# A change to a kernel

A Trainium2 kernel in Tile for eight cores. Each change is traced through the code before it is run; then its result is given, and at the end why.

## The inputs

From the reference program:

~~~python
D_MODEL = 2048
BATCH = 1
SEQ = 256
DEPTH = 2
GRID_W = 64
CTX_LEN = 256
N_MLA_HEADS = 8
Q_RANK = 512
KV_RANK = 256
QK_NOPE = 128
QK_ROPE = 64
V_HEAD = 128
QK_HEAD = QK_NOPE + QK_ROPE
ATTN_SCALE = QK_HEAD ** -0.5
MLA_IN = Q_RANK + KV_RANK + QK_ROPE
MLA_OUT = N_MLA_HEADS * V_HEAD
Q_BLOCK = 128
ROPE_AXIS = QK_ROPE // 2
ROPE_FREQS = ROPE_AXIS // 2
ROPE_THETA = 10000.0
POOL_WIDTH = D_MODEL // 2
POOL_WINDOWS = (2, 4, 8, 16)
POOL_GROUPS = len(POOL_WINDOWS)
POOL_GROUP = POOL_WIDTH // POOL_GROUPS
IN_WIDTH = MLA_IN + POOL_WIDTH
EVEN_MIX_WIDTH = MLA_OUT + POOL_WIDTH
FOURIER_GROUPS = 4
FOURIER_GROUP = D_MODEL // FOURIER_GROUPS
D_FF = 4 * D_MODEL
EPS = 1e-6
N_EVEN = (DEPTH + 1) // 2
N_ODD = DEPTH // 2
kernel_name = 'hybrid_mla_pool_fourier_dit'
_drawn_inputs = setup_float32
def setup_float32(seed: int = 0) -> dict:
    key = jax.random.key(0)
    ks = jax.random.split(key, 20)
    def nrm(k, shape, scale):
        return jax.random.normal(k, shape, jnp.float32) * scale
    return {
        'x': nrm(ks[0], (BATCH, SEQ, D_MODEL), 1.0),
        'c': nrm(ks[1], (BATCH, D_MODEL), 1.0),
        'ctx': nrm(ks[2], (BATCH, CTX_LEN, D_MODEL), 1.0),
        'c_ctx': nrm(ks[3], (D_MODEL,), 1.0),
        'w_mod': nrm(ks[4], (DEPTH, D_MODEL, 6 * D_MODEL), 0.5 * D_MODEL ** -0.5),
        'b_mod': nrm(ks[5], (DEPTH, 6 * D_MODEL), 0.02),
        'norm1': 1.0 + nrm(ks[6], (DEPTH, D_MODEL), 0.05),
        'norm2': 1.0 + nrm(ks[7], (DEPTH, D_MODEL), 0.05),
        'w_in': nrm(ks[8], (N_EVEN, D_MODEL, IN_WIDTH), D_MODEL ** -0.5),
        'q_norm': 1.0 + nrm(ks[9], (N_EVEN, Q_RANK), 0.05),
        'w_uq': nrm(ks[10], (N_EVEN, Q_RANK, N_MLA_HEADS * QK_HEAD), Q_RANK ** -0.5),
        'kv_norm': 1.0 + nrm(ks[11], (N_EVEN, KV_RANK), 0.05),
        'w_ukv': nrm(ks[12], (N_EVEN, KV_RANK, N_MLA_HEADS * (QK_NOPE + V_HEAD)), KV_RANK ** -0.5),
        'w_pool': nrm(ks[13], (N_EVEN, POOL_GROUPS, POOL_GROUP, POOL_GROUP), POOL_GROUP ** -0.5),
        'pool_scale': 1.0 + nrm(ks[14], (N_EVEN, POOL_WIDTH), 0.1),
        'w_out_even': nrm(ks[15], (N_EVEN, EVEN_MIX_WIDTH, D_MODEL), EVEN_MIX_WIDTH ** -0.5),
        'w_out_odd': nrm(ks[16], (N_ODD, D_MODEL, D_MODEL), D_MODEL ** -0.5),
        'w_mlp1': nrm(ks[17], (DEPTH, D_MODEL, D_FF), D_MODEL ** -0.5),
        'w_mlp2': nrm(ks[18], (DEPTH, D_FF, D_MODEL), D_FF ** -0.5),
        'final_norm': 1.0 + nrm(ks[19], (D_MODEL,), 0.05),
    }
def setup_float32(seed=0):
    import zlib
    import numpy as np
    out = dict(_drawn_inputs(seed))
    spreads = {}
    factors = {'ctx': 5.174,
     'norm1': 3.855,
     'q_norm': 8.0,
     'w_uq': 2.997,
     'kv_norm': 8.0,
     'pool_scale': 2.755,
     'norm2': 4.68}
    for name, (base, spread) in spreads.items():
        noise = np.random.default_rng([zlib.crc32(name.encode()), seed]).standard_normal(out[name].shape)
        drawn = base * np.exp(spread * noise) if base else spread * noise
        out[name] = __import__('jax').numpy.asarray(drawn.astype(out[name].dtype))
    for name, factor in factors.items():
        out[name] = (out[name] * factor).astype(out[name].dtype)
    return out
def setup_inputs():
    return {k: jnp.asarray(v).astype(jnp.bfloat16) for k, v in setup_float32(0).items()}
~~~

## The kernel

This version passes the check below. Parts that the changes do not touch are left out, as marked.

~~~python
import numpy as np
import concourse.bass as bass
import concourse.tile as tile
from concourse import mybir
BF = mybir.dt.bfloat16
F16 = mybir.dt.float16
U16 = mybir.dt.uint16
F32 = mybir.dt.float32
A = mybir.AluOpType
AF = mybir.ActivationFunctionType
AX = mybir.AxisListType
ALL8 = ("core_a", "core_b", "hbm")
GROUPS = [list(range(8))]
EPS = 1e-6
SCALE = 192.0 ** -0.5
def input_shard_spec():
    return {
# ... lines 18 to 24 left out
        "pool_scale": (None, ALL8),
# ... lines 26 to 28 left out
        "norm2": (None, ALL8),
        "final_norm": (ALL8,),
    }
def _tables():
    n = np.arange(256)
    row, col = n // 64, n % 64
    inv = 10000.0 ** (-2.0 * np.arange(16) / 32)
    ang = np.stack([row[:, None] * inv, col[:, None] * inv], 1)
# ... lines 37 to 46 left out
        else:
            src, s = a * 32 + f, 1.0
        ab[src, 128 + m] = ab[src, 192 + m] = s
    mt = np.zeros((8, 256, 256))
    for r in range(8):
        w = (2, 4, 8, 16)[r // 2]
        for t in range(256):
            lo, hi = max(0, t - w // 2), min(256, t + w // 2)
            mt[r, lo:hi, t] += 1.0 / (hi - lo)
            mt[r, t, t] -= 1.0
    k = np.arange(512)
    th = 2 * np.pi * (np.outer(k, k) % 512) / 512
    dft = np.stack([np.cos(th), np.sin(th)], 1) / np.sqrt(512.0)
    dft = dft.reshape(512, 2, 2, 256).transpose(2, 0, 1, 3).reshape(2, 512, 512)
    tn = 2 * np.pi * (np.outer(n, n) % 256) / 256
    dfs = np.stack([np.cos(tn), -np.sin(tn)], 0) / 16.0
    return cs_q, cs_k, ab, mt, dft, dfs
def kernel(tc, ins, outs):
    nc = tc.nc
    out = outs[0]
    mm, act, vec = nc.tensor.matmul, nc.scalar.activation, nc.vector
    cs_q, cs_k, ab, mt, dft, dfs = _tables()
    f16 = lambda v, nm: nc.inline_tensor(np.ascontiguousarray(v).astype(np.float16), name=nm)
    d_csq, d_csk, d_ab = f16(cs_q, "t_csq"), f16(cs_k, "t_csk"), f16(ab, "t_ab")
    d_mt, d_dft, d_dfs = f16(mt, "t_mt"), f16(dft, "t_dft"), f16(dfs, "t_dfs")
    d_id16 = f16(np.eye(128), "t_id16")
    d_id32 = nc.inline_tensor(np.eye(128, dtype=np.float32), name="t_id32")
    pid = nc.sync.partition_id()
    ld = nc.sync.dma_start
    lds = nc.scalar.dma_start
    blk = {}
    def open_block(*dsts):
        blk["cm"] = tc.collective(replica_groups=GROUPS, shared_outs=list(dsts), sems=len(dsts))
        blk["cc"] = blk["cm"].__enter__()
        blk["sems"] = list(blk["cc"].sems)
    def close_block():
        assert not blk["sems"]
        blk["cm"].__exit__(None, None, None)
    def exchange(dst, src, pat="R p c -> S p R c", **kw):
        cc, r = blk["cc"], blk["sems"].pop(0)
        inc = cc.remote_dma_broadcast_einops(dst, src, remote_sem=r, **(kw or {"repeat": pat}))
# ... lines 88 to 94 stand in the diff
    ):
        P_mm = lambda shape=(128, 512), dt=F32: psp.tile(list(shape), dt, name="mm", tag="mm", bufs=3)
        P_acc = lambda shape=(128, 512), dt=F32: psp.tile(list(shape), dt, name="acc", tag="acc", bufs=2)
        P_gv = lambda shape: psp.tile(list(shape), F32, name="gv", tag="gv", bufs=1)
        P_tp = lambda shape=(128, 512), dt=F32: psp.tile(list(shape), dt, name="tp", tag="tp", bufs=2)
        id32 = pp.tile([128, 128], F32, name="id32")
        id16 = pp.tile([128, 128], F16, name="id16")
        idb = pp.tile([128, 128], BF, name="idb")
        ones32 = pp.tile([128, 128], F32, name="ones32")
        ones16 = pp.tile([128, 128], F16, name="ones16")
        onesb = pp.tile([128, 8], BF, name="onesb")
        epst = pp.tile([128, 1], F32, name="epst")
        vec.memset(ones32[:], 1.0)
        vec.memset(ones16[:], 1.0)
        vec.memset(onesb[:], 1.0)
        vec.memset(epst[:], EPS)
        CC = pp.tile([128, 2, 2], BF, name="CC")
        lds(out=id16[:], in_=d_id16[:, :])
        lds(out=CC[:, 0, :], in_=ins["c"][0, :].rearrange("(p k) -> p k", p=128))
        lds(out=CC[:, 1, :], in_=ins["c_ctx"][:].rearrange("(p k) -> p k", p=128))
        vec.tensor_copy(idb[:], id16[:])
        SC = pp.tile([128, 2, 2], F16, name="SC")
        for s in range(2):
            act(SC[:, :, s], CC[:, s, :], AF.Silu)
# ... lines 119 to 128 stand in the diff
        X = [XB[:, i, :] for i in range(4)]
        def load_x(i):
            src = ins["x"][0] if i < 2 else ins["ctx"][0]
            for h in range(4):
# ... lines 133 to 142 stand in the diff
            for j in js:
                for q in range(4):
                    pair = []
                    for k in range(2):
                        w = wp.tile([128, 512], BF, name="wm", tag="wm", bufs=20)
                        ld(out=w[:], in_=wm[l][:, k, j * 2048 + q * 512:j * 2048 + q * 512 + 512])
                        pair.append(w)
                    ws.append((j, q, pair))
            return ws
        def mod_job(ws, js, ns):
            ps = P_gv((128, 8, len(js), 2, ns))
            todo = list(ws)
            def step(n):
                for _ in range(min(n, len(todo))):
                    j, q, pair = todo.pop(0)
                    for c in range(4):
                        for k in range(2):
# ... lines 160 to 170 stand in the diff
                vec.tensor_tensor(M[:, ji, :], M[:, ji, :], bias(j), A.add)
            return M
        def load_mlp(l):
            w1, w2 = [], []
            src = ins["w_mlp1"][l].rearrange("(c p) n -> p c n", p=128)
            for jp in range(4):
                w = wp.tile([128, 16, 256], BF, name=f"w1_{jp}", tag=f"w1_{jp}")
                for q in range(8):
                    ld(out=w[:, q * 2:q * 2 + 2, :], in_=src[:, q * 2:q * 2 + 2, jp * 256:(jp + 1) * 256])
                w1.append(w)
            src = ins["w_mlp2"][l].rearrange("(r j q) n -> q r j n", r=8, j=8)
            for p in range(4):
                w = wp.tile([128, 8, 2, 256], BF, name=f"w2_{p}", tag=f"w2_{p}")
                for R in range(8):
                    ld(out=w[:, R, :, :], in_=src[:, R, 2 * p:2 * p + 2, :])
                w2.append(w)
            return w1, w2
        wA = mod_load(0, [0, 1])
        load_x(0)
        load_x(1)
        WL = s1.tile([128, 16, 128], BF, name="WL")
        wi = ins["w_in"][0].rearrange("(c p) n -> p c n", p=128)
        for q in range(2):
            ld(out=WL[:, q * 8:q * 8 + 8, :], in_=wi[:, q * 8:q * 8 + 8, bass.ds(pid * 128, 128)])
        load_x(2)
        load_x(3)
        WP = s1.tile([128, 16, 256], BF, name="WP")
        for q in range(4):
            ld(out=WP[:, q * 4:q * 4 + 4, :], in_=wi[:, q * 4:q * 4 + 4, bass.ds((pid // 2) * 256 + 832, 256)])
        WUQ = s1.tile([128, 4, 192], BF, name="WUQ")
        ld(out=WUQ[:], in_=ins["w_uq"][0].rearrange("(c p) n -> p c n", p=128))
        WUK = s1.tile([128, 2, 256], BF, name="WUK")
        ld(out=WUK[:], in_=ins["w_ukv"][0].rearrange("(c p) n -> p c n", p=128))
        WPO = s1.tile([128, 2, 128], BF, name="WPO")
        ld(out=WPO[:], in_=ins["w_pool"][0, 0].rearrange("(c p) n -> p c n", p=128))
        MT = s1.tile([128, 2, 256], F16, name="MT")
        ld(out=MT[:], in_=d_mt[bass.ds(pid, 1), :, :].rearrange("r (c p) t -> p (r c) t", p=128))
        CSQ = s1.tile([128, 256], F16, name="CSQ")
        ld(out=CSQ[:], in_=d_csq[:, :])
        CSK = s1.tile([64, 512], F16, name="CSK")
        ld(out=CSK[:], in_=d_csk[:, :])
        AB = s1.tile([64, 256], F16, name="AB")
# ... lines 213 to 230 stand in the diff
            ld(out=WO[:, q * 2:q * 2 + 2, :], in_=ins["w_out_even"][0].rearrange("(c p) n -> p c n", p=128)[:, q * 2:q * 2 + 2, :])
        w1, w2 = load_mlp(0)
# ... lines 233 to 257 stand in the diff
        E1 = pp.tile([128, 64], F32, name="E1")
        vec.tensor_copy(E1[:], psA[:].rearrange("p r j b s -> p (r j b s)"))
        R1 = pp.tile([128, 8, 64], F32, name="R1")
# ... lines 261 to 268 stand in the diff
        vec.tensor_reduce(M1[:].rearrange("p r j b s -> p (r j b s)"), R1[:].rearrange("p q c -> p c q"), axis=AX.X, op=A.add)
        rb2 = lambda v: v.rearrange("p (r b) -> p r b", b=2)
        for s in range(2):
            vec.tensor_tensor(M1[:, :, 1, :, s], M1[:, :, 1, :, s], rb2(bsc1[:]), A.add)
            vec.tensor_tensor(M1[:, :, 1, :, s], M1[:, :, 1, :, s], rb2(V[:, 32:48]), A.mult)
            vec.tensor_tensor(M1[:, :, 0, :, s], M1[:, :, 0, :, s], rb2(V[:, 0:16]), A.add)
        RB = s1.tile([128, 8192], F16, name="RB", tag="XB")
        latR = RB[:, 0:4096].rearrange("p (s r c) -> p s r c", s=2, r=8)
        pyR = RB[:, 4096:6144].rearrange("p (r c) -> p r c", r=8)
        atR = RB[:, 6144:8192].rearrange("p (r c) -> p r c", r=8)
        XR = [pp.tile([128, 8, 258], BF, name=f"XR{b}") for b in range(2)]
        Sb = [pp.tile([128, 258], BF, name=f"S{b}") for b in range(2)]
        sR = [pp.tile([128, 8, 2], F32, name=f"sR{i}") for i in range(3)]
        Rmd0 = pp.tile([128, 8, 8], F32, name="Rmd0")
        Rmd1 = pp.tile([128, 8, 8], F32, name="Rmd1")
# ... lines 284 to 296 stand in the diff
                mm(psL[:], lhsT=WL[:, k, :], rhs=hsl, start=k == 0, stop=k == 15)
# ... lines 298 to 318 stand in the diff
            wv = WQ[:, c, 128:192].rearrange("p (a h f) -> p a h f", a=2, h=2)
            wr = WQ[:, c, 192:256].rearrange("p (a h f) -> p a h f", a=2, h=2)
            vec.tensor_scalar(wr[:, :, 0, :], wv[:, :, 1, :], -1.0, None, A.mult)
            vec.tensor_copy(wr[:, :, 1, :], wv[:, :, 0, :])
# ... lines 323 to 328 stand in the diff
        pld = s1.tile([128, 2, 256], F16, name="pld")
        for b in range(2):
            ps = P_mm((128, 256))
            for t in range(2):
                mm(ps[:], lhsT=pl[:, t, b * 128:(b + 1) * 128], rhs=MT[:, t, :], start=t == 0, stop=t == 1)
            vec.tensor_copy(pld[:, b, :], ps[:])
        pyS = s1.tile([128, 256], F16, name="pyS")
        ps = P_mm((128, 256))
        for b in range(2):
# ... lines 338 to 423 stand in the diff
        atS = s1.tile([128, 256], F16, name="atS")
        vec.tensor_copy(atS[:], pso[:])
        gather(atR, atS[:])
        def prep_send(xT, g, a, sh, nm, shs=1.0):
            ax = pp.tile([128, 2, 256], F32, name="ax" + nm, tag="ax", bufs=1)
            ag = pp.tile([128, 2], F32, name="ag" + nm)
            vec.tensor_tensor(ag[:], a, g, A.mult)
            for b in range(2):
                act(ax[:, b, :], xT[:, b, :], AF.Copy, scale=a[:, b:b + 1])
                vec.memset(Sb[b][:, 257:258], 0.0)
                vec.tensor_scalar(Sb[b][:, 256:257], sh[:, b:b + 1], shs, None, A.mult)
            return ax, ag
        def send_half(b, ps, ax, ag, scale_t=None, XR=XR):
            if scale_t is None:
                vec.scalar_tensor_tensor(Sb[b][:, 0:256], ps[:], ag[:, b:b + 1], ax[:, b, :], A.mult, A.add)
            else:
                t = pp.tile([128, 256], F32, name="tx", tag="tx", bufs=2)
                vec.scalar_tensor_tensor(t[:], ps[:], ag[:, b:b + 1], scale_t[:], A.mult, A.mult)
                vec.tensor_tensor(Sb[b][:, 0:256], t[:], ax[:, b, :], A.add)
            gather(XR[b][:], Sb[b][:])
        def send_stats(xT, nm, sR):
            sq = pp.tile([128, 2, 256], BF, name="sq", tag="sq", bufs=1)
            for b in range(2):
                act(sq[:, b, :], xT[:, b, :], AF.Square)
            ps = P_tp((128, 2))
            for t in range(2):
                for b in range(2):
                    mm(ps[:, t:t + 1], lhsT=sq[:, b, t * 128:(t + 1) * 128], rhs=onesb[:, 0:1], start=b == 0, stop=b == 1)
# ... lines 452 to 457 stand in the diff
            r = pp.tile([128, 2], F32, name="r" + nm)
# ... lines 459 to 464 stand in the diff
            for k in range(8):
                mm(psO[b][:], lhsT=WO[:, 8 + k, b * 128:(b + 1) * 128], rhs=pyR[:, k, :], start=k == 0, stop=False)
        for b in range(2):
            ps = psO[b]
            for k in range(8):
# ... lines 470 to 476 stand in the diff
        s2 = s2cm.__enter__()
        def bcast(v, nm, rows=None):
            d = s2.tile([128, 2, 128], F32, name="bd", tag="bd", bufs=2)
            ps = P_tp((128, 2, 128))
            for t in range(2):
                vec.tensor_scalar(d[:, t, :], id32[:], v[:, t:t + 1], None, A.mult)
                mm(ps[:, t, :], lhsT=ones32[:], rhs=d[:, t, :], start=True, stop=True)
            o = pp.tile([128, 256], F32, name=nm)
            nc.scalar.copy(o[:], ps[:].rearrange("p t c -> p (t c)"))
            return o
        def mlp1(w1, invr, AR, XR, fill=()):
            for p in range(4):
                aS = s2.tile([128, 2, 256], BF, name="aS", tag="aS", bufs=2)
                psj = [P_mm((128, 257)) for jj in range(2)]
                blocks = [(0, 0), (1, 0), (0, 1), (1, 1)] if p == 0 else [(0, 0), (0, 1), (1, 0), (1, 1)]
                for jj, b in blocks:
                    ps = psj[jj]
                    for R in range(8):
                        mm(ps[:], lhsT=w1[p][:, 2 * R + b, jj * 128:(jj + 1) * 128], rhs=XR[b][:, R, 0:257],
                           start=(b == 0 and R == 0), stop=(b == 1 and R == 7))
                    if b == 1:
                        t = s2.tile([128, 256], F32, name="tz", tag="tz", bufs=2)
                        vec.scalar_tensor_tensor(t[:], invr[:], ps[:, 256:257], ps[:, 0:256], A.mult, A.add)
                        vec.scalar_tensor_tensor(aS[:, jj, :], t[:], 0.0, t[:], A.max, A.mult)
                gather(AR[p][:], aS[:].rearrange("p a t -> p (a t)"))
                if p < len(fill):
                    fill[p]()
        invr1 = bcast(st1, "invr1")
        psC, stepC = mod_job(wC, [1, 0], 1)
        AR = [s2.tile([128, 8, 512], BF, name=f"AR{p}") for p in range(4)]
        open_block(*[ar[:] for ar in AR], Rmd1a[:])
        mlp1(w1, invr1, AR, XR, [lambda: None, lambda: stepC(2), lambda: stepC(4), lambda: stepC(2)])
# ... lines 509 to 515 stand in the diff
        open_block(XR[0][:], XR[1][:], sR[1][:], Rmd1[:], fR[:], XS[0][:], XS[1][:], sR[2][:])
# ... lines 517 to 523 stand in the diff
            psY = P_acc((128, 256))
            for p in range(4):
                for R in range(8):
                    for jj in range(2):
                        mm(psY[:], lhsT=w2[p][:, R, jj, b * 128:(b + 1) * 128], rhs=AR[p][:, R, jj * 256:(jj + 1) * 256],
                           start=(p == 0 and R == 0 and jj == 0), stop=(p == 3 and R == 7 and jj == 1))
                if b == 0 or p < 2:
                    stepD(3)
# ... lines 532 to 538 stand in the diff
        DS = s2.tile([128, 2, 2, 256], F16, name="DS")
        for s in range(2):
            ld(out=DS[:, s, :, :], in_=d_dfs[s].rearrange("(c p) k -> p c k", p=128))
        WOO = wp.tile([128, 16, 256], BF, name="WOO", tag="WO")
# ... lines 543 to 560 stand in the diff
        for b in range(2):
            ps = P_mm((128, 256))
            for t in range(2):
                for s in range(2):
                    mm(ps[:], lhsT=pf[:, t, s * 256 + b * 128:s * 256 + b * 128 + 128], rhs=DS[:, s, t, :],
                       start=(t == 0 and s == 0), stop=(t == 1 and s == 1), skip_group_check=True)
                    if t == 0 and s == 0:
                        for k in range(4):
                            kk = (k % 2) * 2 + k // 2
                            mm(ps[:, 0:1], lhsT=DF[:, kk, b * 128:(b + 1) * 128], rhs=XG[:, k // 2, k % 2, 256:257], start=False, stop=False, skip_group_check=True)
            if b == 0:
                vec.tensor_copy(fS[:, b, :], ps[:])
# ... lines 573 to 578 stand in the diff
            ps = P_acc((128, 256))
            for k in range(16):
                mm(ps[:], lhsT=WOO[:, k, b * 128:(b + 1) * 128], rhs=fR[:, k // 2, (k % 2) * 256:(k % 2) * 256 + 256],
# ... lines 582 to 588 stand in the diff
        mlp1(w1b, invr3, AR, XS)
        close_block()
        open_block(XR[0][:].bitcast(U16), XR[1][:].bitcast(U16))
        Oall = s2.tile([128, 2, 8, 256], BF, name="O", tag="fR")
# ... lines 593 to 599 stand in the diff
            for b in range(2):
                nc.tensor.transpose(tp[:, t, b * 128:(b + 1) * 128], x3T[:, b, t * 128:(t + 1) * 128], id32[:])
        nc.scalar.copy(x3R[:], tp[:])
        for t in range(2):
            psY = P_acc((128, 256))
            for p in range(4):
                for R in range(8):
                    for jj in range(2):
                        c = jj * 256 + t * 128
                        mm(psY[:], lhsT=AR[p][:, R, c:c + 128], rhs=w2b[p][:, R, jj, :],
                           start=(p == 0 and R == 0 and jj == 0), stop=(p == 3 and R == 7 and jj == 1))
            x4 = s2.tile([128, 256], F32, name="x4", tag="x4", bufs=2)
            x4q = s2.tile([128, 256], F32, name="x4q", tag="x4q", bufs=2)
            ss4 = s2.tile([128, 1], F32, name="ss4", tag="ss4", bufs=2)
            vec.scalar_tensor_tensor(x4[:], psY[:], r3sq[:, t:t + 1], g2b[:], A.mult, A.mult)
            vec.tensor_tensor(x4[:], x4[:], x3R[:, t, :], A.add)
            act(x4q[:], x4[:], AF.Square, accum_out=ss4[:])
            vec.tensor_tensor(Sb[t][:, 0:256], x4[:], fnb[:], A.mult)
            vec.tensor_copy(Sb[t][:, 256:258].bitcast(F32), ss4[:])
            gather(XR[t][:].bitcast(U16), Sb[t][:].bitcast(U16))
            r4 = s2.tile([128, 1], F32, name="r4", tag="r4", bufs=2)
            vec.tensor_reduce(r4[:], XR[t][:, :, 256:258].bitcast(F32).rearrange("p r t -> p t r"), axis=AX.X, op=A.add)
            act(r4[:], r4[:], AF.Sqrt, scale=1.0 / 2048, bias=epst[:])
            vec.reciprocal(r4[:], r4[:])
            O = Oall[:, t]
            for h in range(2):
                if h == 0:
                    vec.tensor_scalar(O[:, 0:4, :], XR[t][:, 0:4, 0:256], r4[:], None, A.mult)
                else:
                    act(O[:, 4:8, :], XR[t][:, 4:8, 0:256], AF.Copy, scale=r4[:])
                ld(out=out[0, t * 128:(t + 1) * 128, h * 1024:(h + 1) * 1024], in_=O[:, h * 4:h * 4 + 4, :].rearrange("p r n -> p (r n)"))
        close_block()
        s2cm.__exit__(None, None, None)
~~~

## The check

Each version is built for the chip and then run in the instruction-level simulator with its race detector on. The run must end, and the outputs must be finite and agree with the reference within bounds. A version can fail by a data race, a semaphore race, a deadlock, NaN or inf, wrong values, a read of memory that it has not written, or a refusal by the build. The simulator fills memory that was never written with NaN and refuses most reads of bytes that still belong to an earlier tile. Tile gives a tile its slot at its first write; tiles of one tag take their slots in the order in which the code first writes them, while other ready work may be reordered; a deadlock over slots is found when the kernel is built.

## Change 1, to the kernel above

~~~diff
--- before.py
+++ after.py
@@ -88,7 +88,7 @@
         cc.wait_inc(r, inc, acquire=[dst])
     gather = exchange
     with (
-        tc.manual_schedule(engines={mybir.EngineType.SP, mybir.EngineType.PE}),
+        tc.manual_schedule(engines={mybir.EngineType.SP, mybir.EngineType.PE, mybir.EngineType.DVE, mybir.EngineType.Activation}),
         tc.sbuf_pool(name="wp", bufs=1) as wp,
         tc.sbuf_pool(name="pp", bufs=1) as pp,
         tc.psum_pool(name="ps", bufs=1) as psp,
@@ -119,10 +119,23 @@
         warm = pp.tile([128, 1], F32, name="warm")
         act(warm[:], epst[:], AF.Sqrt)
         VRa = pp.tile([48, 128], BF, name="VRa")
-        VRb = pp.tile([35, 128], BF, name="VRb")
+        VM = pp.tile([14, 256], BF, name="VM")
+        VRb = pp.tile([7, 128], BF, name="VRb")
         V = pp.tile([128, 96], F32, name="V")
         lds(out=VRa[0:32, :], in_=ins["b_mod"][0, 0:4096].rearrange("(c p) -> c p", p=128))
         lds(out=VRa[32:48, :], in_=ins["norm1"][0].rearrange("(c p) -> c p", p=128))
+        lds(out=id32[:], in_=d_id32[:, :])
+        ldg = nc.gpsimd.dma_start
+        gpid = nc.gpsimd.partition_id()
+        for l, j0, row in ((0, 2, 0), (1, 0, 4)):
+            bsrc = ins["b_mod"][l].rearrange("(j c) -> j c", j=6)
+            ldg(out=VM[row:row + 6 - j0, :], in_=bsrc[j0:6, bass.ds(gpid * 256, 256)])
+        ldg(out=VM[10:11, :], in_=ins["norm1"][1:2, bass.ds(gpid * 256, 256)])
+        ldg(out=VM[11:13, :], in_=ins["norm2"][:, :])
+        ldg(out=VM[13:14, :], in_=ins["final_norm"].rearrange("(o n) -> o n", o=1))
+        ldg(out=VRb[0:1, :], in_=ins["pool_scale"][:, :])
+        ldg(out=VRb[1:5, :], in_=ins["q_norm"].rearrange("o (b p) -> (o b) p", b=4))
+        ldg(out=VRb[5:7, :], in_=ins["kv_norm"].rearrange("o (b p) -> (o b) p", b=2))
         s1cm = tc.sbuf_pool(name="s1", bufs=1)
         s1 = s1cm.__enter__()
         XB = s1.tile([128, 4, 2048], BF, name="XB", tag="XB")
@@ -133,10 +146,9 @@
                 ld(out=X[i][:, h * 512:(h + 1) * 512], in_=src[(i % 2) * 128:(i % 2 + 1) * 128, h * 512:(h + 1) * 512])
         def vec_rows(VR, n, c0):
             vps = P_tp((128, n), BF)
-            nc.tensor.transpose(vps[:], VR[:], idb[0:n, 0:n])
+            nc.tensor.transpose(vps[:], VR, idb[0:n, 0:n])
             vec.tensor_copy(V[:, c0:c0 + n], vps[:])
-        bias0 = V[:, 48:56].rearrange("p (b j) -> p j b", b=2)
-        bias1 = V[:, 56:68].rearrange("p (b j) -> p j b", b=2)
+        VMv = V[:, 48:76].rearrange("p (b j) -> p j b", b=2)
         wm = [ins["w_mod"][l].rearrange("(p k) n -> p k n", p=128) for l in range(2)]
         def mod_load(l, js):
             ws = []
@@ -160,11 +172,11 @@
                             mm(ps[:, 2 * q + c // 2, js.index(j), c % 2, :], lhsT=pair[k][:, c * 128:(c + 1) * 128],
                                rhs=SC[:, k, 0:ns], start=k == 0, stop=k == 1)
             return ps, step
-        def mod_own(ps, js, bias, nm, Rr):
-            n = 2 * len(js)
-            E = pp.tile([128, 8, n], F32, name="E" + nm)
+        def mod_send(ps, js, nm, Rr):
+            E = pp.tile([128, 8, 2 * len(js)], F32, name="E" + nm)
             vec.tensor_copy(E[:], ps[:].rearrange("p r j b s -> p r (j b s)"))
             exchange(Rr[:], E[:], rearrange="R p S c -> S p R c")
+        def mod_fin(js, bias, nm, Rr):
             M = pp.tile([128, len(js), 2], F32, name="M" + nm)
             vec.tensor_reduce(M[:].rearrange("p j b -> p (j b)"), Rr[:].rearrange("p r c -> p c r"), axis=AX.X, op=A.add)
             for ji, j in enumerate(js):
@@ -213,18 +225,6 @@
         ld(out=AB[:], in_=d_ab[:, :])
         XO = s1.tile([128, 2, 256], BF, name="XO")
         ld(out=XO[:], in_=ins["x"][0].rearrange("(t p) n -> p t n", p=128)[:, :, bass.ds(pid * 256, 256)])
-        lds(out=id32[:], in_=d_id32[:, :])
-        for b in range(2):
-            for l, j0, row in ((0, 2, 0), (1, 0, 8)):
-                bsrc = ins["b_mod"][l].rearrange("(j r b p) -> j r b p", j=6, r=8, b=2)
-                n = 6 - j0
-                ld(out=VRb[row + b * n:row + b * n + n, :], in_=bsrc[j0:6, bass.ds(pid, 1), b, :].rearrange("j r p -> j (r p)"))
-        ld(out=VRb[20:22, :], in_=ins["norm1"][1].rearrange("(r b p) -> r b p", r=8, b=2)[bass.ds(pid, 1), :, :].rearrange("r b p -> (r b) p"))
-        ld(out=VRb[22:26, :], in_=ins["norm2"].rearrange("l (b p) -> (l b) p", b=2))
-        ld(out=VRb[26:28, :], in_=ins["final_norm"].rearrange("(b p) -> b p", b=2))
-        ld(out=VRb[28:29, :], in_=ins["pool_scale"][:, :])
-        ld(out=VRb[29:33, :], in_=ins["q_norm"].rearrange("o (b p) -> (o b) p", b=4))
-        ld(out=VRb[33:35, :], in_=ins["kv_norm"].rearrange("o (b p) -> (o b) p", b=2))
         wB = mod_load(0, [2, 3, 4, 5])
         WO = wp.tile([128, 16, 256], BF, name="WO", tag="WO")
         for q in range(8):
@@ -233,25 +233,28 @@
         wC = mod_load(1, [1, 0])
         wD = mod_load(1, [2, 3, 4, 5])
         HT = s1.tile([128, 16, 512], F16, name="HT")
-        def norm_T(s):
+        def norm_a(s):
             xns = []
             for t in range(2):
                 i = 2 * s + t
-                ss = s1.tile([128, 1], F32, name="ss", tag="ss", bufs=2)
-                xn = s1.tile([128, 2048], F16, name="xn", tag="xn", bufs=2)
-                if t == 0:
+                ss = s1.tile([128, 1], F32, name="ss", tag="ss", bufs=4)
+                xn = s1.tile([128, 2048], F16, name="xn", tag="xn", bufs=4)
+                if i == 1:
+                    vec.scalar_tensor_tensor(xn[:], X[i], 1.0, X[i], A.mult, A.mult, accum_out=ss[:])
+                else:
                     act(xn[:], X[i], AF.Square, accum_out=ss[:])
-                else:
-                    vec.scalar_tensor_tensor(xn[:], X[i], 1.0, X[i], A.mult, A.mult, accum_out=ss[:])
-                rs = s1.tile([128, 1], F32, name="rs", tag="rs", bufs=2)
+                rs = s1.tile([128, 1], F32, name="rs", tag="rs", bufs=4)
                 act(rs[:], ss[:], AF.Sqrt, scale=1.0 / 2048, bias=epst[:])
+                xns.append((i, xn, rs))
+            return xns
+        def norm_b(xns, banks):
+            for t, (i, xn, rs) in enumerate(xns):
                 vec.reciprocal(rs[:], rs[:])
                 vec.tensor_scalar(xn[:], X[i], rs[:], None, A.mult)
-                xns.append(xn)
-            tps = [(P_tp if q == 3 else P_mm)((128, 4, 256), F16) for q in range(4)]
-            for t in range(2):
+            tps = [psp.tile([128, 4, 256], F16, name=tag, tag=tag, bufs=n) for tag, n in banks]
+            for t, (i, xn, rs) in enumerate(xns):
                 for k in range(16):
-                    nc.tensor.transpose(tps[k // 4][:, k % 4, t * 128:(t + 1) * 128], xns[t][:, k * 128:(k + 1) * 128], id16[:])
+                    nc.tensor.transpose(tps[k // 4][:, k % 4, t * 128:(t + 1) * 128], xn[:, k * 128:(k + 1) * 128], id16[:])
             return tps
         psA, stepA = mod_job(wA, [0, 1], 2)
         stepA(8)
@@ -261,8 +264,11 @@
         open_block(R1[:])
         gather(R1[:], E1[:])
         close_block()
-        vec_rows(VRa, 48, 0)
-        xT_ps = norm_T(0)
+        vec_rows(VRa[:], 48, 0)
+        xns = norm_a(0)
+        T0 = norm_b(xns, [("mm", 3), ("mm", 3), ("mm", 3), ("tp", 2)])
+        cns = norm_a(1)
+        T1 = norm_b(cns, [("tp", 2), ("acc", 2), ("gv", 1), ("mm", 3)])
         bsc1 = pp.tile([128, 16], F32, name="bsc1")
         vec.tensor_scalar(bsc1[:], V[:, 16:32], 1.0, None, A.add)
         M1 = pp.tile([128, 8, 2, 2, 2], F32, name="M1")
@@ -284,13 +290,13 @@
         Rmd1a = pp.tile([128, 8, 4], F32, name="Rmd1a")
         open_block(latR[:, 0], latR[:, 1], pyR, Rmd0[:], atR, XR[0][:], XR[1][:], sR[0][:])
         for s in range(2):
-            tps = xT_ps if s == 0 else norm_T(1)
+            tps = (T0, T1)[s]
             psL = P_acc((128, 256))
             for k in range(16):
                 R, b = k // 2, k % 2
                 hsl, src = HT[:, k, s * 256:(s + 1) * 256], tps[k // 4][:, k % 4, :]
                 a_, sh_ = M1[:, R, 1, b, s:s + 1], M1[:, R, 0, b, s:s + 1]
-                if k % 2 == 1:
+                if k % 8 in (1, 4, 6):
                     act(hsl, src, AF.Identity, scale=a_, bias=sh_)
                 else:
                     vec.tensor_scalar(hsl, src, a_, sh_, A.mult, A.add)
@@ -298,21 +304,15 @@
             latS = s1.tile([128, 256], F16, name=f"latS{s}")
             vec.tensor_copy(latS[:], psL[:])
             gather(latR[:, s], latS[:])
-            if s == 0:
-                psB, stepB = mod_job(wB, [2, 3, 4, 5], 1)
-                stepB(4)
-        vec_rows(VRb, 35, 48)
+        for b in range(2):
+            vec_rows(VM[:, b * 128:(b + 1) * 128], 14, 48 + 14 * b)
+        vec_rows(VRb[:], 7, 76)
         x0T = pp.tile([128, 2, 256], F32, name="x0T")
         tpo = P_tp((128, 2, 256), BF)
         for b in range(2):
             for t in range(2):
                 nc.tensor.transpose(tpo[:, b, t * 128:(t + 1) * 128], XO[:, t, b * 128:(b + 1) * 128], idb[:])
         vec.tensor_copy(x0T[:], tpo[:])
-        stepB(4)
-        psP = [P_mm((128, 256)) for t in range(2)]
-        for t in range(2):
-            for k in range(16):
-                mm(psP[t][:], lhsT=HT[:, k, t * 128:(t + 1) * 128], rhs=WP[:, k, :], start=k == 0, stop=k == 15)
         WQ = s1.tile([128, 4, 256], F16, name="WQ")
         for c in range(4):
             vec.tensor_scalar(WQ[:, c, 0:192], WUQ[:, c, :], V[:, 77 + c:78 + c], None, A.mult)
@@ -323,6 +323,10 @@
         WK = s1.tile([128, 2, 256], F16, name="WK")
         for c in range(2):
             vec.tensor_scalar(WK[:, c, :], WUK[:, c, :], V[:, 81 + c:82 + c], None, A.mult)
+        psP = [P_mm((128, 256)) for t in range(2)]
+        for t in range(2):
+            for k in range(16):
+                mm(psP[t][:], lhsT=HT[:, k, t * 128:(t + 1) * 128], rhs=WP[:, k, :], start=k == 0, stop=k == 15)
         pl = s1.tile([128, 2, 256], F16, name="pl")
         for t in range(2):
             vec.tensor_copy(pl[:, t, :], psP[t][:])
@@ -338,86 +342,98 @@
             mm(ps[:], lhsT=WPO[:, b, :], rhs=pld[:, b, :], start=b == 0, stop=b == 1)
         vec.tensor_scalar(pyS[:], ps[:], V[:, 76:77], None, A.mult)
         gather(pyR, pyS[:])
-        stepB(4)
-        sqL = s1.tile([128, 8, 256], BF, name="sqL", tag="xn", bufs=2)
+        psB, stepB = mod_job(wB, [2, 3, 4, 5], 1)
+        sqL = s1.tile([128, 8, 256], BF, name="sqL", tag="xn", bufs=4)
         sqk = sqL[:, 4:8, :].rearrange("p (s c) t -> p s c t", s=2)
+        nrm = P_tp((128, 6))
+        rr = s1.tile([128, 6], F32, name="rr")
+        qsc = s1.tile([128, 2], F32, name="qsc")
+        dg = s1.tile([128, 4, 128], F16, name="dg")
+        t12 = s1.tile([64, 2, 256], F16, name="t12")
+        qnT = s1.tile([128, 2, 256], F16, name="qnT")
+        krD = s1.tile([128, 512], F16, name="krD")
+        rkS = s1.tile([128, 512], F32, name="rkS")
+        knT = s1.tile([128, 512], F16, name="knT")
+        VV = s1.tile([128, 4, 128], F16, name="VV")
+        psN = P_acc()
+        psv = P_acc((128, 4, 128))
+        def kv_half(s):
+            for kb in (2 * s, 2 * s + 1):
+                for c in range(2):
+                    mm(nrm[:, kb:kb + 1], lhsT=sqk[:, s, c, (kb % 2) * 128:(kb % 2) * 128 + 128], rhs=onesb[:, 0:1], start=c == 0, stop=c == 1)
+        def kv_proj(s):
+            for c in range(2):
+                mm(psN[:, s * 256:(s + 1) * 256], lhsT=WK[:, c, 0:128], rhs=latR[:, s, 4 + c, :], start=c == 0, stop=c == 1)
+            for kb in (2 * s, 2 * s + 1):
+                for c in range(2):
+                    mm(psv[:, kb, :], lhsT=latR[:, s, 4 + c, (kb % 2) * 128:(kb % 2) * 128 + 128], rhs=WK[:, c, 128:256], start=c == 0, stop=c == 1)
+        vec.tensor_tensor(sqk[:, 0], latR[:, 0, 4:6, :], latR[:, 0, 4:6, :], A.mult)
         act(sqL[:, 0:4, :], latR[:, 0, 0:4, :], AF.Square)
-        for s in range(2):
-            vec.tensor_tensor(sqk[:, s], latR[:, s, 4:6, :], latR[:, s, 4:6, :], A.mult)
-        nrm = P_tp((128, 6))
-        for kb in range(4):
-            for c in range(2):
-                mm(nrm[:, kb:kb + 1], lhsT=sqk[:, kb // 2, c, (kb % 2) * 128:(kb % 2) * 128 + 128], rhs=onesb[:, 0:1], start=c == 0, stop=c == 1)
+        psq = [P_mm((128, 256)) for h in range(2)]
+        for h in range(2):
+            for c in range(4):
+                mm(psq[h][:], lhsT=WQ[:, c, h * 128:(h + 1) * 128], rhs=latR[:, 0, c, :], start=c == 0, stop=c == 3)
+        kv_half(0)
         for qb in range(2):
             for c in range(4):
                 mm(nrm[:, 4 + qb:5 + qb], lhsT=sqL[:, c, qb * 128:(qb + 1) * 128], rhs=onesb[:, 0:1], start=c == 0, stop=c == 3)
-        rr = s1.tile([128, 6], F32, name="rr")
+        for h in range(2):
+            vec.tensor_tensor(t12[:, h, :], latR[0:64, 0, 6, :], CSK[:, h * 256:(h + 1) * 256], A.mult)
+        kv_proj(0)
+        psk = P_mm()
+        mm(psk[:, 0:256], lhsT=AB[:, 0:128], rhs=t12[:, 0, :], start=True, stop=False)
+        mm(psk[:, 0:256], lhsT=AB[:, 128:256], rhs=t12[:, 1, :], start=False, stop=True)
+        vec.tensor_copy(qnT[:, 0, :], psq[0][:])
+        vec.tensor_tensor(qnT[:, 1, :], psq[1][:], CSQ[:], A.mult)
+        stepB(4)
+        vec.tensor_tensor(sqk[:, 1], latR[:, 1, 4:6, :], latR[:, 1, 4:6, :], A.mult)
+        kv_half(1)
+        mm(psk[:, 256:512], lhsT=AB[:, 0:128], rhs=latR[0:64, 1, 6, :], start=True, stop=True)
+        kv_proj(1)
         act(rr[:, 0:4], nrm[:, 0:4], AF.Sqrt, scale=1.0 / 256, bias=epst[:])
         act(rr[:, 4:6], nrm[:, 4:6], AF.Sqrt, scale=1.0 / 512, bias=epst[:])
+        act(warm[:], epst[:], AF.Exp)
         vec.reciprocal(rr[:], rr[:])
-        qsc = s1.tile([128, 2], F32, name="qsc")
-        vec.tensor_scalar(qsc[:], rr[:, 4:6], SCALE, None, A.mult)
-        dg = s1.tile([128, 4, 128], F16, name="dg")
         rkb = P_mm()
         for kb in range(4):
             vec.tensor_scalar(dg[:, kb, :], id16[:], rr[:, kb:kb + 1], None, A.mult)
             mm(rkb[:, kb * 128:(kb + 1) * 128], lhsT=ones16[:], rhs=dg[:, kb, :], start=True, stop=True)
-        rkS = s1.tile([128, 512], F32, name="rkS")
+        vec.tensor_scalar(qsc[:], rr[:, 4:6], SCALE, None, A.mult)
+        nc.scalar.copy(krD[:], psk[:])
         nc.scalar.copy(rkS[:], rkb[:])
-        stepB(2)
-        t12 = s1.tile([64, 2, 256], F16, name="t12")
-        for h in range(2):
-            vec.tensor_tensor(t12[:, h, :], latR[0:64, 0, 6, :], CSK[:, h * 256:(h + 1) * 256], A.mult)
-        psk = P_mm()
-        mm(psk[:, 0:256], lhsT=AB[:, 0:128], rhs=t12[:, 0, :], start=True, stop=False)
-        mm(psk[:, 0:256], lhsT=AB[:, 128:256], rhs=t12[:, 1, :], start=False, stop=True)
-        mm(psk[:, 256:512], lhsT=AB[:, 0:128], rhs=latR[0:64, 1, 6, :], start=True, stop=True)
-        krD = s1.tile([128, 512], F16, name="krD")
-        nc.scalar.copy(krD[:], psk[:])
-        qnT = s1.tile([128, 2, 256], F16, name="qnT")
-        for h in range(2):
-            ps = P_mm((128, 256))
-            for c in range(4):
-                mm(ps[:], lhsT=WQ[:, c, h * 128:(h + 1) * 128], rhs=latR[:, 0, c, :], start=c == 0, stop=c == 3)
-            if h == 0:
-                vec.tensor_copy(qnT[:, 0, :], ps[:])
-            else:
-                vec.tensor_tensor(qnT[:, 1, :], ps[:], CSQ[:], A.mult)
-        ps = P_mm()
-        for s in range(2):
-            for c in range(2):
-                mm(ps[:, s * 256:(s + 1) * 256], lhsT=WK[:, c, 0:128], rhs=latR[:, s, 4 + c, :], start=c == 0, stop=c == 1)
-        knT = s1.tile([128, 512], F16, name="knT")
-        vec.tensor_tensor(knT[:], ps[:], rkS[:], A.mult)
-        psv = P_mm((128, 4, 128))
-        for kb in range(4):
-            for c in range(2):
-                mm(psv[:, kb, :], lhsT=latR[:, kb // 2, 4 + c, (kb % 2) * 128:(kb % 2) * 128 + 128], rhs=WK[:, c, 128:256], start=c == 0, stop=c == 1)
-        VV = s1.tile([128, 4, 128], F16, name="VV")
+        vec.tensor_tensor(knT[:], psN[:], rkS[:], A.mult)
+        stepB(4)
+        PT = s1.tile([128, 4, 256], F16, name="PT")
+        pss, pr, tpT = [], [], []
+        for qb in range(2):
+            ps = P_mm()
+            mm(ps[:], lhsT=qnT[:, 1, qb * 128:(qb + 1) * 128], rhs=krD[:], start=True, stop=False)
+            mm(ps[:], lhsT=qnT[:, 0, qb * 128:(qb + 1) * 128], rhs=knT[:], start=False, stop=True)
+            pss.append(ps)
+        stepB(4)
+        for qb in range(2):
+            mx = s1.tile([128, 1], F32, name="mx", tag="mx", bufs=2)
+            vec.reduce_max(mx[:], pss[qb][:], axis=AX.X)
+            nb = s1.tile([128, 1], F32, name="nb", tag="nb", bufs=2)
+            vec.tensor_scalar(nb[:], mx[:], qsc[:, qb:qb + 1], -1.0, A.mult, A.mult)
+            p_ = s1.tile([128, 512], F16, name="pr", tag="pr", bufs=2)
+            sm = s1.tile([128, 1], F32, name="sm", tag="sm", bufs=2)
+            act(p_[:], pss[qb][:], AF.Exp, scale=qsc[:, qb:qb + 1], bias=nb[:], accum_out=sm[:])
+            pr.append((p_, sm))
+        for qb in range(2):
+            p_, sm = pr[qb]
+            vec.reciprocal(sm[:], sm[:])
+            vec.tensor_scalar(p_[:], p_[:], sm[:], None, A.mult)
+            tp = P_tp((128, 4, 128), F16)
+            for kb in range(4):
+                nc.tensor.transpose(tp[:, kb, :], p_[:, kb * 128:(kb + 1) * 128], id16[:])
+            tpT.append(tp)
         for kb in range(4):
             act(VV[:, kb, :], psv[:, kb, :], AF.Copy, scale=rr[:, kb:kb + 1])
-        stepB(2)
-        PT = s1.tile([128, 4, 256], F16, name="PT")
         for qb in range(2):
-            pss = P_mm()
-            mm(pss[:], lhsT=qnT[:, 0, qb * 128:(qb + 1) * 128], rhs=knT[:], start=True, stop=False)
-            mm(pss[:], lhsT=qnT[:, 1, qb * 128:(qb + 1) * 128], rhs=krD[:], start=False, stop=True)
-            mx = s1.tile([128, 1], F32, name="mx", tag="mx", bufs=2)
-            vec.reduce_max(mx[:], pss[:], axis=AX.X)
-            nb = s1.tile([128, 1], F32, name="nb", tag="nb", bufs=2)
-            vec.tensor_scalar(nb[:], mx[:], qsc[:, qb:qb + 1], -1.0, A.mult, A.mult)
-            pr = s1.tile([128, 512], F16, name="pr", tag="pr", bufs=2)
-            sm = s1.tile([128, 1], F32, name="sm", tag="sm", bufs=2)
-            act(pr[:], pss[:], AF.Exp, scale=qsc[:, qb:qb + 1], bias=nb[:], accum_out=sm[:])
-            vec.reciprocal(sm[:], sm[:])
-            vec.tensor_scalar(pr[:], pr[:], sm[:], None, A.mult)
-            tp = P_tp((128, 4, 128), F16)
-            for kb in range(4):
-                nc.tensor.transpose(tp[:, kb, :], pr[:, kb * 128:(kb + 1) * 128], id16[:])
-            vec.tensor_copy(PT[:, :, qb * 128:(qb + 1) * 128], tp[:])
-        MD0 = mod_own(psB, [2, 3, 4, 5], lambda j: bias0[:, j - 2, :], "md0", Rmd0)
-        a2_0 = pp.tile([128, 2], F32, name="a2_0")
-        vec.scalar_tensor_tensor(a2_0[:], MD0[:, 2, :], 1.0, V[:, 70:72], A.add, A.mult)
+            vec.tensor_copy(PT[:, :, qb * 128:(qb + 1) * 128], tpT[qb][:])
+        stepB(4)
+        mod_send(psB, [2, 3, 4, 5], "md0", Rmd0)
         pso = P_mm((128, 256))
         for kb in range(4):
             mm(pso[:], lhsT=VV[:, kb, :], rhs=PT[:, kb, :], start=kb == 0, stop=kb == 3)
@@ -452,6 +468,7 @@
             sS = pp.tile([128, 2], F32, name="sS" + nm)
             vec.tensor_copy(sS[:], ps[:])
             gather(sR[:], sS[:])
+        def fin_stats(nm, sR):
             st = pp.tile([128, 2], F32, name="st" + nm)
             vec.tensor_reduce(st[:], sR[:].rearrange("p r t -> p t r"), axis=AX.X, op=A.add)
             act(st[:], st[:], AF.Sqrt, scale=1.0 / 2048, bias=epst[:])
@@ -459,6 +476,9 @@
             vec.reciprocal(r[:], st[:])
             return st, r
         x1T = pp.tile([128, 2, 256], F32, name="x1T")
+        MD0 = mod_fin([2, 3, 4, 5], lambda j: VMv[:, j - 2, :], "md0", Rmd0)
+        a2_0 = pp.tile([128, 2], F32, name="a2_0")
+        vec.scalar_tensor_tensor(a2_0[:], MD0[:, 2, :], 1.0, VMv[:, 11, :], A.add, A.mult)
         ax0, ag0 = prep_send(x0T, MD0[:, 0, :], a2_0, MD0[:, 1, :], "0")
         psO = [P_acc((128, 256)) for b in range(2)]
         for b in range(2):
@@ -470,7 +490,8 @@
                 mm(ps[:], lhsT=WO[:, k, b * 128:(b + 1) * 128], rhs=atR[:, k, :], start=False, stop=k == 7)
             send_half(b, ps, ax0, ag0)
             vec.scalar_tensor_tensor(x1T[:, b, :], ps[:], MD0[:, 0, b:b + 1], x0T[:, b, :], A.mult, A.add)
-        st1, r1 = send_stats(x1T, "1", sR[0])
+        send_stats(x1T, "1", sR[0])
+        st1, r1 = fin_stats("1", sR[0])
         close_block()
         s1cm.__exit__(None, None, None)
         s2cm = tc.sbuf_pool(name="s2", bufs=1)
@@ -509,7 +530,8 @@
         r1sq = pp.tile([128, 2], F32, name="r1sq")
         vec.tensor_tensor(r1sq[:], r1[:], r1[:], A.mult)
         r1b = bcast(r1sq, "r1b")
-        MD1a = mod_own(psC, [1, 0], lambda j: bias1[:, j, :], "md1a", Rmd1a)
+        mod_send(psC, [1, 0], "md1a", Rmd1a)
+        MD1a = mod_fin([1, 0], lambda j: VMv[:, 4 + j, :], "md1a", Rmd1a)
         close_block()
         fR = s2.tile([128, 8, 512], F16, name="fR", tag="fR")
         XS = [s2.tile([128, 8, 258], BF, name=f"XS{b}") for b in range(2)]
@@ -517,7 +539,7 @@
         psD, stepD = mod_job(wD, [2, 3, 4, 5], 1)
         a1_1 = pp.tile([128, 2], F32, name="a1_1")
         a2_1 = pp.tile([128, 2], F32, name="a2_1")
-        vec.scalar_tensor_tensor(a1_1[:], MD1a[:, 0, :], 1.0, V[:, 68:70], A.add, A.mult)
+        vec.scalar_tensor_tensor(a1_1[:], MD1a[:, 0, :], 1.0, VMv[:, 10, :], A.add, A.mult)
         x2T = pp.tile([128, 2, 256], F32, name="x2T")
         ax1, ag1 = prep_send(x1T, MD0[:, 3, :], a1_1, MD1a[:, 1, :], "1", 16.0)
         for b in range(2):
@@ -532,7 +554,7 @@
             send_half(b, psY, ax1, ag1, r1b)
             vec.scalar_tensor_tensor(x2T[:, b, :], psY[:], MD0[:, 3, b:b + 1], r1b[:], A.mult, A.mult)
             vec.tensor_tensor(x2T[:, b, :], x2T[:, b, :], x1T[:, b, :], A.add)
-        st2, r2 = send_stats(x2T, "2", sR[1])
+        send_stats(x2T, "2", sR[1])
         DF = s2.tile([128, 4, 512], F16, name="DF")
         for q in range(2):
             ld(out=DF[:, 2 * q:2 * q + 2, :], in_=d_dft[bass.ds(pid % 2, 1), q * 256:(q + 1) * 256, :].rearrange("r (c p) k -> p (r c) k", p=128))
@@ -543,18 +565,21 @@
         for q in range(8):
             ld(out=WOO[:, q * 2:q * 2 + 2, :], in_=ins["w_out_odd"][0].rearrange("(c p) n -> p c n", p=128)[:, q * 2:q * 2 + 2, :])
         w1b, w2b = load_mlp(1)
-        MD1 = mod_own(psD, [2, 3, 4, 5], lambda j: bias1[:, j, :], "md1", Rmd1)
-        vec.scalar_tensor_tensor(a2_1[:], MD1[:, 2, :], 1.0, V[:, 72:74], A.add, A.mult)
+        mod_send(psD, [2, 3, 4, 5], "md1", Rmd1)
         XG = s2.tile([128, 2, 2, 258], BF, name="XG")
         vpid = nc.vector.partition_id()
         for b in range(2):
             vec.tensor_copy(XG[:, b], XR[b][:, bass.ds((vpid // 2) * 2, 2), :])
         pf = s2.tile([128, 2, 512], F16, name="pf")
+        psF = [P_mm() for t in range(2)]
         for t in range(2):
-            ps = P_mm()
+            ps = psF[t]
             for k in range(4):
                 kk = (k % 2) * 2 + k // 2
                 mm(ps[:], lhsT=XG[:, k // 2, k % 2, t * 128:(t + 1) * 128], rhs=DF[:, kk, :], start=k == 0, stop=k == 3)
+        st2, r2 = fin_stats("2", sR[1])
+        for t in range(2):
+            ps = psF[t]
             act(pf[:, t, 0:256], ps[:, 0:256], AF.Copy, scale=r2[:, t:t + 1])
             vec.tensor_scalar(pf[:, t, 256:512], ps[:, 256:512], r2[:, t:t + 1], None, A.mult)
         fS = s2.tile([128, 2, 256], F16, name="fS")
@@ -573,6 +598,8 @@
             else:
                 nc.scalar.copy(fS[:, b, :], ps[:])
         gather(fR[:], fS[:].rearrange("p b t -> p (b t)"))
+        MD1 = mod_fin([2, 3, 4, 5], lambda j: VMv[:, 4 + j, :], "md1", Rmd1)
+        vec.scalar_tensor_tensor(a2_1[:], MD1[:, 2, :], 1.0, VMv[:, 12, :], A.add, A.mult)
         ax2, ag2 = prep_send(x2T, MD1[:, 0, :], a2_1, MD1[:, 1, :], "2")
         x3T = pp.tile([128, 2, 256], F32, name="x3T")
         for b in range(2):
@@ -582,7 +609,8 @@
                    start=k == 0, stop=k == 15)
             send_half(b, ps, ax2, ag2, XR=XS)
             vec.scalar_tensor_tensor(x3T[:, b, :], ps[:], MD1[:, 0, b:b + 1], x2T[:, b, :], A.mult, A.add)
-        st3, r3 = send_stats(x3T, "3", sR[2])
+        send_stats(x3T, "3", sR[2])
+        st3, r3 = fin_stats("3", sR[2])
         close_block()
         open_block(*[ar[:] for ar in AR])
         invr3 = bcast(st3, "invr3")
@@ -593,7 +621,7 @@
         r3sq = pp.tile([128, 2], F32, name="r3sq")
         vec.tensor_tensor(r3sq[:], r3[:], r3[:], A.mult)
         g2b = bcast(MD1[:, 3, :], "g2b")
-        fnb = bcast(V[:, 74:76], "fnb")
+        fnb = bcast(VMv[:, 13, :], "fnb")
         x3R = pp.tile([128, 2, 256], F32, name="x3R")
         tp = P_tp((128, 2, 256))
         for t in range(2):
~~~

### Trace

1. The diff in order:
   - `manual_schedule` gains DVE and Activation.
   - `VM` [14,256] and `VRb` [7,128] replace the 35-row tile. Their loads move to the GpSimd queue, and `id32`'s load moves earlier on ACT.
   - `vec_rows` takes an AP, and `VMv` covers V columns 48:76.
   - `mod_own` splits into `mod_send` and `mod_fin`.
   - `norm_T` splits into `norm_a` and `norm_b`. `ss`, `rs` and `xn` get 4 slots, and PSUM tags come from a list.
   - T0 and T1 are both made before `M1`; the evacuation split is now `k % 8 in (1, 4, 6)`.
   - The WP matmuls move behind WQ/WK, and `stepB` moves into attention.
   - Attention is reordered, with `psN` and `psv` on tag `acc`.
   - `send_stats` splits off `fin_stats`. MD0, MD1 and `psF` move.

2. Do the new rows fill V as it is read? `VM[row:row + 6 - j0]` writes rows 0:4 (l=0, j=2..5) and 4:10 (l=1, j=0..5). Rows 10, 11:13 and 13 complete all 14. Two transposes write V[:,48:62] and V[:,62:76]; `VRb` writes 76:83. `VMv[:, j - 2]`, `4 + j`, 10, 11, 12 and 13 name b_mod l0, b_mod l1, norm1[1], norm2[0], norm2[1] and final_norm. Pool scale stays at column 76, q_norm at 77..80, kv_norm at 81..82. Each partition of VM takes 256 values, rows 0:11 at `gpid * 256`, and the halves by b match the old (r b p) order. Every byte of `VM` and `VRb` has a writer ahead of its transpose.

3. Are the GpSimd loads legal? They are plain same-dtype copies from DRAM into SBUF; the Trainium skill's DMA page lets GpSimd issue such loads as SWDGE. The dynamic offset uses GpSimd's own partition id. DVE's two-port modes can delay descriptor generation, which costs time only.

4. PSUM for T0/T1 under fixed order: can PE and DVE wait on each other? Slots are mm 3, acc 2, gv 1, tp 2, eight banks.
   - `psA` holds gv until the E1 copy; `VRa`'s transpose holds one tp until its V copy.
   - T0 takes mm, mm, mm, tp. T1[0] takes the tp slot that `VRa` gave back, T1[1] an acc, T1[2] the gv after E1.
   - T1[3] needs a fourth mm, so PE stops at t=0, k=12 until T0[0] is evacuated.
   - That evacuation is s=0, k=0..3: DVE for 0, 2, 3 and ACT for 1. It needs `M1`, from R1 and V, and no later PE work. On DVE everything ahead of it (`norm_b(cns)`'s `tensor_scalar`, `bsc1`, `M1`) needs ACT statistics, `X`, V and the exchange, and no later PE work.
   - PE therefore resumes. `psL` for s=0 takes the second acc; for s=1 it needs either `latS0` copied or T1[1] read. Neither needs `psL` s=1. No cycle here.

5. Next, gv and wm. `psB` takes gv after T1[2]'s last read at s=1, k=11. `wA` is 16 wm tiles, `wB` 32, over 20 slots. SP stalls after the 20th wB tile until stepB. What does PE need before stepB that SP loads after wB? WO, w1 and w2 are first read later; WP, WUQ, WUK, WPO, MT, CSQ, CSK, AB and XO are all loaded ahead of wB. The first `stepB(4)` uses 8 tiles already loaded. Four calls of 4 consume the 16 entries, all before `mod_send`. The queue drains.

6. Attention, mm rotation by first write: psP0, psP1, pld0, pld1, pyS, psq0, psq1, psk, rkb, pss0, pss1, pso. psk needs pyS's bank, freed by the DVE scale before. rkb needs psq0, freed by the `qnT[:, 0]` copy. pss0 needs psq1, freed by `qnT[:, 1]`. pss1 needs psk, freed by ACT's `krD` copy, which follows ACT's Sqrt pair and waits for PE's `kv_half(1)`; that stands before pss on PE. pso needs rkb, freed by `rkS`. For tp: tpo, nrm, then tpT0 and tpT1; nrm is read by the Sqrts earlier. For acc: `psN` and `psv` release at `knT` and `VV`, before `psO`. Every wait points backward.

7. Do accumulation groups still hold? `nrm` columns open and close one at a time. `psk[:, 256:512]` uses start after the first half has closed; the Trainium skill's PSUM page says first_mm clears bits, not data, so the first half stays. `psN` and `psv` halves close likewise. Swapping the qnT/knT order in `pss` moves start and stop correctly. DVE's `qnT[:, 1]` has one PSUM input only.

8. Semaphores pop in order. Block 2 lists latR0, latR1, pyR, Rmd0, atR, XR0, XR1, sR0; calls come as latS0, latS1, pyS, `mod_send`, atS, then the sends and `send_stats`. The fourth block lists XR0, XR1, sR1, Rmd1, fR, XS0, XS1, sR2, and the split calls keep that order. `mod_fin` for md0 and md1 reads Rr after its exchange.

9. Name order: MD0 and `a2_0` are written before `prep_send` "0"; MD1 and `a2_1` before "2"; r2 from `fin_stats` before `pf`; st1 and r1 before `bcast`. `psF` takes two mm banks; the first fS tile takes the third, and the second reuses `psF[0]`'s after `pf`. `warm` is rewritten by Exp from `epst`, harmless.

10. Space: xn grows 8192 bytes. wp: 20480 + 32768 + 32768 + 8192 = 94208. s1: XB 16384, HT 16384, xn 16384, WL 4096, WP 8192 and the rest about 26900, so near 88300. pp: about 37400. The sum is near 219900, or 214.8 KiB, against 224 KiB active and about 208 usable. Does it overflow? Tiles get slots at first write, and pp's tx, x2T, x3T, x3R, the five bcast outputs, Emd1a and Emd1 (13696 bytes) are written only after `s1` closes. Peak while s1 lives is then about 206200 bytes, 201.4 KiB. It fits on that reading; if pp is reserved whole from the start, it does not. The printed lines do not settle the reservation.

11. xn reuse: `sqL` is the fifth xn tile, 4096 bytes, first written after PE's T0/T1 transposes. RB replaces XB after the `norm_b` reads of X[3], ahead of the latR writes.

12. Forecast: no cycle, misindex or unwritten read is found. The riskiest new access is T1[3]'s write into T0[0]'s bank, closed by evacuations that need only `M1`. The remaining doubt is the SBUF total of step 10. A pass is more likely than a refusal for space.

Verdict before the run: it passes the check (chance of passing: 66 in 100).

### Result

The version was refused by the build.

~~~text
ValueError: Not enough space for pool "s1" with 86.5 kb per partition, max_allocated=0 in MemoryType.SB. There was 78.8125 kb per partition left
Pool allocated at kernel.py:157
~~~

## Trying a fix

Step 10 left open whether `pp` is reserved whole; the build does reserve it. Pool "s1" asks 86.5 kb against 78.8125 left, 7.6875 kb short. Two added `xn` slots cost 8 kb, so `xn`, and `sqL` on its tag, must return to two.

~~~diff
--- before.py
+++ after.py
@@ -239,5 +239,5 @@
                 i = 2 * s + t
                 ss = s1.tile([128, 1], F32, name="ss", tag="ss", bufs=4)
-                xn = s1.tile([128, 2048], F16, name="xn", tag="xn", bufs=4)
+                xn = s1.tile([128, 2048], F16, name="xn", tag="xn", bufs=2)
                 if i == 1:
                     vec.scalar_tensor_tensor(xn[:], X[i], 1.0, X[i], A.mult, A.mult, accum_out=ss[:])
@@ -344,5 +344,5 @@
         gather(pyR, pyS[:])
         psB, stepB = mod_job(wB, [2, 3, 4, 5], 1)
-        sqL = s1.tile([128, 8, 256], BF, name="sqL", tag="xn", bufs=4)
+        sqL = s1.tile([128, 8, 256], BF, name="sqL", tag="xn", bufs=2)
         sqk = sqL[:, 4:8, :].rearrange("p (s c) t -> p s c t", s=2)
         nrm = P_tp((128, 6))
~~~

The pool falls to 78.5 kb, 0.3125 kb under the room. The new waits are `norm_a(1)` rewriting `xn` after T0's transposes, and `sqL` after T1's. T0's transposes need only `xns`, `id16` and free PSUM slots, nothing from `norm_a(1)`, so no cycle appears. The remaining risk is a fault in the fixed DVE and Activation order or the collectives that the space refusal hid. Chance of passing: 72 in 100.

The patched version passed the check.

The build accepts the pool and the whole check passes; the patched version was not run on a chip. It cures the fault, giving up two `xn` slots: `norm_a(1)`'s squares now wait for T0's transposes. The `xn` slots need not be the place, against "must return to two": `x2T`, `x3T`, `x3R` and the `bcast` outputs, 11264 bytes of `pp`, are used only while `s2` is open and could move there, untested.

## Why change 1 failed

The rule comes from the message: a pool is refused unless its whole size fits in what the pools opened before it left. When a tile is first written decides its slot, not the pool's size, so `pp` tiles written after `s1` closes still count against `s1`. Before the change, `bufs=2` on `xn` kept the sum within the room, by less than one 4096-byte slot.

On a chip. The build refuses this version, so no program exists and nothing reaches a chip.

The trace in hindsight. Step 10 went wrong after nearly finding the fault. It summed "near 219900, or 214.8 KiB" against "about 208 usable", which is over by about 6900 bytes, close to the real shortfall of 7872. Its `s1` figure of 88300 was also near the real 88576.

It then leaned on a reading that subtracts 13696 bytes of `pp` tiles written "only after `s1` closes". Its own `wp` figure tests that reading. From about 208 KiB, or about 212800 bytes, take the 94208 of `wp` and the 80704 that the message leaves: about 37900 remain for `pp`, close to the trace's full total of about 37400. Without the late tiles `pp` would be near 23700.

Step 12 treated the overflow as a remaining doubt instead of the deciding fact. For the order of waits and semaphores, steps 4, 5, 6 and 8 hold, and the patched version, which keeps that order, passed.

To carry over. When a change raises `bufs` or adds tiles in any SBUF pool, add the full sizes of the pools that are open together, including tiles first written later, and compare the sum with about 208 KiB per partition.
